# A change to a kernel

A Trainium2 kernel in Tile. Each change is traced through the code before it is run; then its result is given, and at the end why.

## The inputs

From the reference program:

~~~python
D_MODEL = 1024
BATCH = 1
SEQ = 512
DEPTH = 1
GRID_W = 64
HEAD_DIM = 64
NA_HEADS = 8
NA_KH_MAX = 8
NA_KW = 16
NA_QBLK = 16
NA_BAND = 2 * NA_KW
NA_W = NA_HEADS * HEAD_DIM
GQA_HEADS = 8
GQA_KV_HEADS = 2
GQA_QBLK = 128
ROPE_THETA = 10000.0
GQA_Q_W = GQA_HEADS * HEAD_DIM
GQA_KV_W = GQA_KV_HEADS * HEAD_DIM
MEM_TOKENS = 256
MEM_HEADS = 4
MEM_HEAD_DIM = 128
MEM_W = MEM_HEADS * MEM_HEAD_DIM
N_BRANCH = 3
BRANCH_WIDTH = 512
GATE_W = N_BRANCH * D_MODEL
IN_W = 3 * NA_W + GQA_Q_W + 2 * GQA_KV_W + MEM_W + GATE_W
N_EXPERTS = 16
EC_CAPACITY_FACTOR = 2
D_FF_EXPERT = 1024
LN_EPS = 1e-5
RMS_EPS = 1e-6
DN_ALPHA = (2 * DEPTH) ** 0.25
DN_BETA = (8 * DEPTH) ** -0.25
NEG_INF = -1e30
kernel_name = "hybrid_natten_gqa_mem_ec_moe_deepnorm"
_drawn_inputs = setup_inputs
def setup_inputs(seed: int = 0) -> dict:
    key = jax.random.key(seed)
    ks = jax.random.split(key, 20)
    def nrm(k, shape, scale):
        return jax.random.normal(k, shape, jnp.float32) * scale
    return {
        "x": nrm(ks[0], (BATCH, SEQ, D_MODEL), 1.0),
        "mem": nrm(ks[1], (BATCH, MEM_TOKENS, D_MODEL), 1.0),
        "w_in": nrm(ks[2], (DEPTH, D_MODEL, IN_W), D_MODEL ** -0.5),
        "b_gate": nrm(ks[3], (DEPTH, GATE_W), 0.1),
        "na_rpb": nrm(ks[4], (DEPTH, NA_HEADS, 2 * NA_KH_MAX - 1, 2 * NA_KW - 1), 0.05),
        "gqa_q_gain": 1.0 + nrm(ks[5], (DEPTH, HEAD_DIM), 0.1),
        "gqa_k_gain": 1.0 + nrm(ks[6], (DEPTH, HEAD_DIM), 0.1),
        "w_mem_kv": nrm(ks[7], (DEPTH, D_MODEL, 2 * MEM_W), D_MODEL ** -0.5),
        "w_branch": nrm(ks[8], (DEPTH, N_BRANCH, BRANCH_WIDTH, D_MODEL), BRANCH_WIDTH ** -0.5),
        "w_out": nrm(ks[9], (DEPTH, D_MODEL, D_MODEL), D_MODEL ** -0.5 * DN_BETA),
        "ln1_g": 1.0 + nrm(ks[10], (DEPTH, D_MODEL), 0.1),
        "ln1_b": nrm(ks[11], (DEPTH, D_MODEL), 0.02),
        "w_router": nrm(ks[12], (DEPTH, D_MODEL, N_EXPERTS), D_MODEL ** -0.5),
        "w_gate_up": nrm(ks[13], (DEPTH, N_EXPERTS, D_MODEL, 2 * D_FF_EXPERT), D_MODEL ** -0.5),
        "w_down": nrm(ks[14], (DEPTH, N_EXPERTS, D_FF_EXPERT, D_MODEL), D_FF_EXPERT ** -0.5 * DN_BETA),
        "ln2_g": 1.0 + nrm(ks[15], (DEPTH, D_MODEL), 0.1),
        "ln2_b": nrm(ks[16], (DEPTH, D_MODEL), 0.02),
    }
def setup_inputs(seed=0):
    import zlib
    import numpy as np
    out = dict(_drawn_inputs(seed))
    spreads = {}
    factors = {'b_gate': 8.0,
     'na_rpb': 26.693,
     'gqa_q_gain': 8.0,
     'gqa_k_gain': 8.0,
     'ln1_b': 2.799,
     'ln2_b': 2.869}
    for name, (base, spread) in spreads.items():
        noise = np.random.default_rng([zlib.crc32(name.encode()), seed]).standard_normal(out[name].shape)
        drawn = base * np.exp(spread * noise) if base else spread * noise
        out[name] = __import__('jax').numpy.asarray(drawn.astype(out[name].dtype))
    for name, factor in factors.items():
        out[name] = (out[name] * factor).astype(out[name].dtype)
    return out
~~~

## The kernel

This version passes the check below. Parts that the changes do not touch are left out, as marked.

~~~python
import math
from contextlib import ExitStack
import concourse.bass as bass
import concourse.tile as tile
from concourse import mybir
from concourse.masks import make_identity
from concourse._compat import with_exitstack
F32 = mybir.dt.float32
F32R = mybir.dt.float32r
F16 = mybir.dt.float16
I32 = mybir.dt.int32
AF = mybir.ActivationFunctionType
ALU = mybir.AluOpType
AX = mybir.AxisListType
PSUM = bass.MemoryType.PSUM
P = 128
D = 1024
S = 512
KD = 8
NT = 4
NEXP = 16
CAP = 64
DN_ALPHA = 2.0 ** 0.25
LN_EPS = 1e-5
RMS_EPS = 1e-6
# ... lines 26 to 32 stand in the diff
N_EARLY = 12
X_SCALE = 1024.0
A_SCALE = 16384.0
@with_exitstack
def layer_kernel(ctx: ExitStack, tc: tile.TileContext, xt, xn, first0, wu, bgate, rpb, gains, wrt,
                 lnp, lnt, wgu, wdn, csn, nmask, tri, iota, out, dbg=None):
    nc = tc.nc
    dbg = dbg or {}
    def dump(name, ap):
        if name in dbg:
            nc.sync.dma_start(dbg[name], ap)
    cp = ctx.enter_context(tc.tile_pool(name="cp", bufs=1))
    rp = ctx.enter_context(tc.tile_pool(name="rp", bufs=1))
    sp = ctx.enter_context(tc.tile_pool(name="sp", bufs=4))
    ps = ctx.enter_context(tc.tile_pool(name="ps", bufs=1, space=PSUM))
    ctx.enter_context(tc.manual_schedule())
    def R(tag, shape, name, dt=F32, bufs=None):
        return rp.tile(shape, dt, name=name, tag=tag, bufs=bufs)
    PS_BUFS = {"mm": 3, "S": 2, "T": 2, "Y": 1}
    class Halves:
        def __init__(self, a, b):
            self.t = (a, b)
        def __getitem__(self, ix):
            k = ix[1]
            if isinstance(k, slice):
                h = k.start // 4
                k = slice(k.start - 4 * h, k.stop - 4 * h)
            else:
                h, k = divmod(k, 4)
            return self.t[h][(ix[0], k) + tuple(ix[2:])]
    def RH(tag, name, dt=F32R):
        return Halves(*(R(tag + c, [P, 4, S], name + c, dt) for c in "ab"))
    def PB(tag, name, shape=(P, 512)):
        return ps.tile(list(shape), F32, name=name, tag=tag, bufs=PS_BUFS[tag])
    def small(shape, name, dt=F32, bufs=2):
        return sp.tile(shape, dt, name=name, tag=name, bufs=bufs)
    def hi_lo(hi, lo, src):
# ... lines 70 to 77 stand in the diff
            nc.vector.scalar_tensor_tensor(y, a, 1.5, y, op0=ALU.add, op1=ALU.mult)
    def rsqrt_col(var, scale):
        v, hv, y, a = (small([P, 1], n) for n in ("rq_v", "rq_h", "rq_y", "rq_a"))
        nc.gpsimd.tensor_scalar(v, var, scale, LN_EPS, op0=ALU.mult, op1=ALU.add)
        nc.gpsimd.tensor_scalar(hv, v, -0.5, None, op0=ALU.mult)
        nc.gpsimd.tensor_scalar(y.bitcast(I32), v.bitcast(I32), -0.5, RSQRT_SEED, op0=ALU.mult, op1=ALU.add)
        for _ in range(3):
            nc.gpsimd.tensor_scalar(a, y, hv, y, op0=ALU.mult, op1=ALU.mult)
            nc.gpsimd.tensor_scalar(y, a, 1.5, y, op0=ALU.add, op1=ALU.mult)
        return y
    twins = {}
    def twin(tag, dt=F32):
        if tag not in twins:
            twins[tag] = [R(tag, [P, 2, 1024], f"{tag}_twin", dt), 0]
        t = twins[tag]
        t[1] += 1
        return t[0][:, (t[1] - 1) % 2]
    def hi_tile(i):
        if i % 3 == 2:
            return R("hi3", [P, 1024], f"whi{i}", F32R)
        return R("hi", [P, 1024], f"whi{i}", F32R, bufs=2)
    class Stream:
        AHEAD_DMA = 2
        def __init__(self):
            self.nd = 0
            self.ns = 0
            self.used = 0
            self.raw = {}
            self.hl = {}
        def _dma(self):
            i = self.nd
            if 2 <= i < 10:
                if i % 2 == 0:
                    self.wide = R(("A7", "A8", "B0", "B1")[i // 2 - 1], [P, 2, 1024], f"raw{i}")
                t = self.wide[:, i % 2]
            else:
                t = twin("raw")
            nc.sync.dma_start(t, wu[i])
            self.raw[i] = t
# ... lines 117 to 119 left out
        def _split(self):
# ... lines 121 to 123 left out
            raw = self.raw.pop(i)
            if i == N_UNITS - 1:
                both = R("A7", [P, 2, 1024], "wlast", F32R)
                hi, lo = both[:, 0], both[:, 1]
            else:
                hi = hi_tile(i)
                lo = lo_tile(i)
            hi_lo(hi, lo, raw)
            self.hl[i] = (hi, lo)
# ... lines 133 to 144 left out
    def lo_tile(i):
        if i % 3 == 2:
            return R("lo2", [P, 1024], f"wlo{i}", F32R)
        return twin("lo", F32R)
    after = {}
    ws = Stream()
    fr = [R(t, [P, 2, 768], f"first{j}") for j, t in enumerate(("A2", "Ma"))]
    fh = [R(t, [P, 2, 768], f"firsth{j}", F32R) for j, t in enumerate(("A3", "E0"))]
    fl = [R(t, [P, 2, 768], f"firstl{j}", F32R) for j, t in enumerate(("A4", "Mb"))]
# ... lines 154 to 162 left out
    xh = RH("G0", "xh")
    xl = RH("G1", "xl")
    xr = [R("A0", [P, 4, S], "xr0"), R("A1", [P, 4, S], "xr1")]
# ... lines 166 to 183 left out
    warm = PB("Y", "warm")
    for _ in range(9):
        nc.tensor.matmul(warm[:, :P], ident, ident, start=True, stop=True)
    consts = R("oh", [P, 504], "consts")
# ... lines 188 to 197 left out
    iota_t = cp.tile([P, CAP], F32, name="iota_t")
    nc.sync.dma_start(iota_t, iota)
    wr_t = cp.tile([P, KD, NEXP], F32, name="wr_t")
    nc.sync.dma_start(wr_t, wrt)
    lnT = cp.tile([P, 5, KD], F32, name="lnT")
# ... lines 203 to 205 left out
    gT = cp.tile([P, KD], F32, name="gT")
# ... lines 207 to 213 left out
    def t_unit(acc, u, rh, rl):
        h = u[0].rearrange("p (k c) -> p k c", k=KD)
        lo = u[1].rearrange("p (k c) -> p k c", k=KD)
        t_piece(acc, lambda k: h[:, k], lambda k: lo[:, k], rh, rl, KD)
    def n_chunk(acc, us, ah, al, m, hooks={}):
        c = slice(m * P, (m + 1) * P)
        for k in range(KD):
            hooks.get(k, lambda: None)()
            h = us[k // 4][0].rearrange("p (k c) -> p k c", k=4)[:, k % 4]
            lo = us[k // 4][1].rearrange("p (k c) -> p k c", k=4)[:, k % 4]
            nc.tensor.matmul(acc, ah[:, k, c], h, start=(k == 0), stop=False)
            nc.tensor.matmul(acc, ah[:, k, c], lo, start=False, stop=False)
            nc.tensor.matmul(acc, al[:, k, c], h, start=False, stop=(k == KD - 1))
    def first_unit(acc):
        for i in range(4):
# ... lines 229 to 231 left out
            for k in ks:
                nc.tensor.matmul(acc, first_part(fh, k, 512, P), meml[:, k], start=False, stop=False)
                nc.tensor.matmul(acc, first_part(fl, k, 512, P), memh[:, k], start=False, stop=(k == KD - 1))
    ST = {}
    def g_mem():
# ... lines 237 to 240 left out
        qm = R("A2", [P, 4, S], "qmT")
        ST.update(mkT=mk, mv=mv, qmT=qm)
        def k_item(h):
            u, = ws.take()
            ws.prefetch()
            acc = PB("mm", f"mk{h}")
# ... lines 247 to 254 left out
        def q_item(h):
            u, = ws.take()
            ws.prefetch()
            acc = PB("mm", f"qm{h}")
            t_unit(acc, u, xh, xl)
            yield
            nc.scalar.activation(qm[:, h], acc, AF.Copy, scale=1.0 / math.sqrt(128.0))
        def v_item(q):
            us = ws.take(2)
            for m in range(2):
                acc = PB("mm", f"mv{q}{m}")
# ... lines 266 to 278 left out
    def rope_stages(q, zs, nh, which):
# ... lines 280 to 285 left out
        ss = small([P, n], f"ss{n}", bufs=1)
        rs = small([P, n], f"rs{n}", bufs=1)
        def s1():
            nc.scalar.activation(sq, z, AF.Square)
        def s2():
            nc.vector.tensor_reduce(ss, sq, axis=AX.X, op=ALU.add)
            nc.vector.tensor_scalar(ss, ss, 1.0 / 64.0, RMS_EPS, op0=ALU.mult, op1=ALU.add)
            rsqrt(rs, ss, small([P, n], f"sh{n}", bufs=1), small([P, n], f"sa{n}", bufs=1))
        def s3():
            nc.vector.tensor_tensor(z, z, rs[:, :, None].to_broadcast([P, n, 64]), op=ALU.mult)
            nc.vector.tensor_tensor(z, z, gain_t[:, which, None, :].to_broadcast([P, n, 64]), op=ALU.mult)
        def s4():
# ... lines 298 to 301 left out
            cb = csn_t[:, :, 0, None, :].to_broadcast([P, NT, nh, 32])
            sb = csn_t[:, :, 1, None, :].to_broadcast([P, NT, nh, 32])
# ... lines 304 to 306 left out
            for i, op in enumerate((ALU.subtract, ALU.add)):
                nc.gpsimd.tensor_tensor(d2[:, :, :, :, i], t2[:, :, :, :, i], u2[:, :, :, :, i], op=op)
        def heads_T(pair):
            tp = PB("mm", f"rT{q}{pair}", (P, NT, P))
# ... lines 311 to 314 left out
        def sk():
            tp = heads_T(0)
            for g in range(2):
# ... lines 318 to 320 left out
                for o in (0, 64):
                    nc.vector.tensor_tensor(klo[o:o + 64, g], src, khh[o:o + 64, g].bitcast(F32), op=ALU.subtract)
        def sq_(pair):
            hp = 2 * (q - 1) + pair
            tp = heads_T(pair)
            for h in range(2):
# ... lines 327 to 331 left out
                nc.vector.tensor_tensor(d[lb:lb + 64], src, d[hb:hb + 64].bitcast(F32), op=ALU.subtract)
# ... lines 333 to 336 left out
    def g_gqa():
        kk = R("A7", [P, 4, S], "kk", F32R)
        b1t = R("B1", [P, 2, 1024], "vgt")
        vg = b1t[:, 0, :512].rearrange("p (m f) -> p m f", m=NT)
        ST.update(khh=kk[:, 0:2], klo=kk[:, 2:4], vg=vg, qs=(R("A4", [P, 4, S], "qs0", F32R), R("A8", [P, 4, S], "qs1", F32R)),
                  rope=(R("VS", [P, 1024], "ropesq"), b1t[:, 1]), zr=R("B0", [P, 2, 1024], "ropeout"))
        for q in range(3):
            us = ws.take(2)
            zs = ST["A5" if q % 2 else "A6"][:, 1, :512 if q == 0 else 1024].rearrange("p (m c) -> p m c", m=NT)
            for m in range(NT):
                acc = PB("mm", f"gq{q}{m}")
# ... lines 348 to 356 left out
    def g_na_v():
        v = R("B0", [P, NT, S], "v_na")
        ST["v_na"] = v
        for q in range(2):
            us = ws.take(2)
            for m in range(NT):
                acc = PB("mm", f"nv{q}{m}")
# ... lines 364 to 371 left out
    def gate_piece(g, j, dst):
        u, = ws.take()
        ws.prefetch()
        acc = PB("mm", f"gate{g}{j}")
        t_unit(acc, u, xh, xl)
        return lambda: nc.scalar.activation(dst, acc, AF.Tanh, bias=bg_t[:, g * 8 + j:g * 8 + j + 1], scale=0.5)
    def proj_piece(u, jj, yh, yl, nm):
        acc = PB("mm", nm)
        h = u[0].rearrange("p (k c) -> p k c", k=4)[:, :, jj * P:(jj + 1) * P]
        lo = u[1].rearrange("p (k c) -> p k c", k=4)[:, :, jj * P:(jj + 1) * P]
        t_piece(acc, lambda k: h[:, k], lambda k: lo[:, k], yh, yl, 4)
        return acc
    def g_branch(g, first, pre=None):
        if first:
            ST["macc"] = RH("M", "macc", F32)
        macc = ST["macc"]
        for jp in range(4):
# ... lines 389 to 397 left out
            for jj in range(2):
# ... lines 399 to 403 left out
                else:
                    tmp = R("tmp", [P, S], f"tm{g}{j}", bufs=2)
                    nc.vector.scalar_tensor_tensor(tmp, th[jj], 1.0, acc, op0=ALU.add, op1=ALU.mult)
                    nc.gpsimd.tensor_tensor(macc[:, j], macc[:, j], tmp, op=ALU.add)
            if pre:
                yield from pre(jp)
    def g_na_qk(hp):
        if hp == 0:
            ST["nqk"] = R("A0", [P, 4, S], "nqk", F32R)
            ST["nklo"] = R("A1", [P, 2, S], "nklo", F32R)
        st, klo = ST["nqk"], ST["nklo"]
        for i in range(2):
            u, = ws.take()
            ws.prefetch()
            acc = PB("mm", f"nqk{hp}{i}")
            t_unit(acc, u, xh, xl)
            yield
            for h in range(2):
# ... lines 422 to 424 left out
                if i == 0:
                    q = st[:, h]
                    nc.scalar.activation(q[hb:hb + 64], src, AF.Copy, scale=0.125)
                    nc.vector.scalar_tensor_tensor(q[lb:lb + 64], src, 0.125, q[hb:hb + 64].bitcast(F32),
                                                   op0=ALU.mult, op1=ALU.subtract)
                else:
# ... lines 431 to 433 left out
                    for o in (hb, lb):
                        nc.vector.tensor_tensor(klo[o:o + 64, h], src, k[o:o + 64].bitcast(F32), op=ALU.subtract)
    def g_na_gates():
        sg = [R("A4", [P, 4, S], "sg0"), R("A7", [P, 4, S], "sg1")]
# ... lines 438 to 442 left out
    def recip_norm(pt, sm, heads):
        rc = small([P, 2], "rc")
# ... lines 445 to 447 left out
    class MemUnit:
# ... lines 449 to 455 left out
        def soft(self):
            self.p = twin("P")[:, :512].rearrange("p (h c) -> p h c", h=2)
            nm = small([P, 2], "nm")
            self.sm = small([P, 2], "sm")
            nc.vector.tensor_reduce(nm, self.s, axis=AX.X, op=ALU.max, negate=True)
# ... lines 461 to 469 left out
        def tev(self):
            self.pt = twin("PT")[:, :512].rearrange("p (k c) -> p k c", k=4)
            nc.vector.tensor_copy(self.pt, self.t)
        def PV(self):
            self.y = PB("Y", f"my{self.hp}{self.m}", (P, 2, P))
# ... lines 475 to 479 left out
        def yev(self):
            yh, yl = ST["y2"]
            d = (slice(None), slice(2 * self.hp, 2 * self.hp + 2), slice(self.m * P, (self.m + 1) * P))
            hi_lo(yh[d], yl[d], self.y)
    class GqaUnit:
        def __init__(self, hp, m):
            self.hp, self.m = hp, m
        def S(self):
            self.s = []
            for h in range(2):
                g = self.hp // 2
                tok = slice(self.m * P, (self.m + 1) * P)
                q = ST["qs"][g][:, 2 * (self.hp % 2) + h, tok]
# ... lines 493 to 496 left out
        def soft(self):
            self.p = twin("P").rearrange("p (h c) -> p h c", h=2)
            self.sm = small([P, 2], "sm")
            nm = small([P, 2], "nm")
            for h in range(2):
                nc.vector.tensor_reduce(nm[:, h:h + 1], self.s[h], axis=AX.X, op=ALU.max, negate=True)
# ... lines 503 to 513 left out
        def tev(self):
            self.pt = twin("PT").rearrange("p (h k c) -> p h k c", h=2, k=4)
            nc.vector.tensor_copy(self.pt[:, 0], self.t[0])
            nc.scalar.copy(self.pt[:, 1], self.t[1])
        def PV(self):
            self.y = PB("Y", f"gy{self.hp}{self.m}")
# ... lines 520 to 524 left out
        def yev(self):
            yh, yl = ST["y1"]
            d = (slice(None), self.hp, slice(self.m * P, (self.m + 1) * P))
            hi_lo(yh[d], yl[d], self.y[:, :P])
    def na_bias(hp):
# ... lines 530 to 536 left out
        bm = R("A8" if hp % 2 == 0 else "B1", [P, 2, 3, 256], f"bm{hp}")
        for ty in range(3):
            for h in range(2):
                nc.gpsimd.tensor_tensor(
                    bm[:, h, ty].rearrange("p (b r c) -> p r b c", b=4, r=8),
                    bf[:, h, :, 16 - 8 * ty:48 - 8 * ty].rearrange("p r (b c) -> p r b c", b=4),
                    mask_t[:, ty, None, :].to_broadcast([P, 8, 32]).rearrange("p r (b c) -> p r b c", b=4),
                    op=ALU.add)
        ST[f"bm{hp}"] = bm
    class NaUnit:
# ... lines 547 to 560 left out
        def soft(self):
            self.p = twin("P").rearrange("p (h i c) -> p h i c", h=2, i=2)
            nm = small([P, 2, 2], "nm4")
            self.sm = small([P, 2, 2], "sm4")
            bm = ST[f"bm{self.hp}"]
            for h in range(2):
                nc.vector.tensor_tensor(self.p[:, h], self.s[h], bm[:, h, self.cp2:self.cp2 + 2], op=ALU.add)
                nc.vector.tensor_reduce(nm[:, h], self.p[:, h], axis=AX.X, op=ALU.max, negate=True)
# ... lines 569 to 571 left out
        def norm(self):
            rc = small([P, 2, 2], "rc4")
# ... lines 574 to 583 left out
        def tev(self):
            self.pt = twin("PT").rearrange("p (h k c) -> p h k c", h=2, k=4)
            nc.vector.tensor_copy(self.pt[:, 0], self.t[0])
            nc.scalar.copy(self.pt[:, 1], self.t[1])
        def PV(self):
            self.y = PB("Y", f"ny{self.id}", (P, 2, 256))
# ... lines 590 to 600 left out
        def yev(self):
            yh, yl = ST["y0"]
            d = (slice(None), self.hp, slice(2 * self.cp2 * P, 2 * (self.cp2 + 1) * P))
# ... lines 604 to 634 left out
    at = Attn()
    def run(gen, every=0.0, delay=0):
        acc = -every * delay
# ... lines 638 to 644 left out
    class Ring:
        def __init__(self):
            self.order = []
            for e in range(NEXP):
# ... lines 649 to 652 left out
                self.order += [("gu", e, k) for k in range(lead, KD)]
            self.order += [("dn", NEXP - 1, k) for k in range(4)]
            self.first = list(RING)
            self.again = [t for t in RING if t not in ONCE]
# ... lines 657 to 659 left out
        def load(self):
# ... lines 661 to 668 left out
            if tag in PAIRED:
                t = [R(g, [P, D], f"{kind}{e}_{k}_{j}") for j, g in enumerate(PAIRED[tag])]
# ... lines 671 to 680 left out
        def upto(self, n):
            while self.n < min(n, len(self.order)):
                self.load()
        def more(self, limit):
            self.upto(min(limit, self.n + 1))
        def get(self, *key):
            return self.t.pop(key)
        def done(self, *key):
# ... lines 689 to 691 left out
            self.upto(len(self.first) + self.freed)
    ring = Ring()
    for i in range(7):
        after[N_UNITS - 14 + i] = [lambda: ring.more(7)]
    run(g_mem())
    dump("mkT", ST["mkT"])
    ST["y2"] = (R("A0", [P, 4, S], "ymh", F32R), R("A1", [P, 4, S], "yml", F32R))
    at.add([MemUnit(hp, m) for hp in range(2) for m in range(NT)])
# ... lines 700 to 702 left out
    ST["y1"] = (R("A2", [P, 4, S], "ygh", F32R), R("A3", [P, 4, S], "ygl", F32R))
    at.add([GqaUnit(hp, m) for hp in range(4) for m in range(NT)])
# ... lines 705 to 709 left out
    at.add([NaUnit(0, i) for i in range(2)])
# ... lines 711 to 723 left out
    pos = rt[:, 1].rearrange("p (m e) -> p m e", m=NT)
    cnt = rt[:, 2:4].rearrange("p a (m e) -> p m a e", m=NT)
    st_all = rt[:, 5:7].rearrange("p a b -> p (a b)")[:, :96].rearrange("p (m q s) -> p m q s", m=NT, q=4)
    ones_f = rt[:, 7:9].rearrange("p a b -> p (a b)")
    nc.gpsimd.memset(ones_f, 1.0)
    lgA = rt[:, 9].rearrange("p (m e) -> p m e", m=NT)
    rb = rt[:, 10][:, :NEXP]
    wsum = rt[:, 10][:, NEXP:3 * NEXP].rearrange("p (a e) -> p a e", a=2)
    ones_h = cp.tile([P, P], F16, name="ones_h")
    nc.gpsimd.memset(ones_h, 1.0)
    wg_t = rt[:, 2:4].rearrange("p a (k e) -> p (a k) e", e=NEXP)
    wb_t = rt[:, 0:2].rearrange("p a (k e) -> p (a k) e", e=NEXP)
    wps = []
    def router_scale():
        for i, w in enumerate((wg_t, wb_t)):
            nc.vector.tensor_tensor(w, wr_t, lnT[:, i, :, None].to_broadcast([P, KD, NEXP]), op=ALU.mult)
            nc.vector.tensor_reduce(wsum[:, i], w.rearrange("p k e -> p e k"), axis=AX.X, op=ALU.add)
    def router_sums():
        wps.append(PB("mm", "wps")[:, :2 * NEXP])
        nc.tensor.matmul(wps[0], ones_f, wsum.rearrange("p a e -> p (a e)"), start=True, stop=True)
    def router_centre():
        nc.vector.tensor_copy(rb, wps[0][:, NEXP:])
        nc.vector.scalar_tensor_tensor(wg_t, wps[0][:, None, :NEXP].to_broadcast([P, KD, NEXP]), -1.0 / D, wg_t,
                                       op0=ALU.mult, op1=ALU.add)
    bg.extend([lambda: None, router_scale, lambda: None, router_sums, router_centre])
    run(g_na_gates(), 1.0)
# ... lines 750 to 757 stand in the diff
        for jp in range(4):
            u, = ws.take()
            ws.prefetch()
            for jj in range(2):
                j = 2 * jp + jj
                acc = proj_piece(u, jj, *ST["y0"], f"pr0{j}")
                yield
# ... lines 765 to 777 stand in the diff
    def load_x1(h):
        X1.append(R("M" + "ab"[h], [P, 2, D], f"x1{h}"))
        nc.sync.dma_start(X1[h], xn[:, 2 * h:2 * h + 2])
    def x1(m):
        return X1[m // 2][:, m % 2]
    for i, f in enumerate((lambda: load_x1(0), lambda: load_x1(1), lambda: ring.more(8), lambda: ring.more(9),
                           lambda: ring.more(10))):
        after[N_UNITS - 5 + i] = [f]
    run(g_na_proj())
    a01 = R("t", [48, P], "a01", bufs=2)
    a23 = R("t", [48, 64 + P], "a23", bufs=2)
    nc.gpsimd.memset(a01, 0.0)
    nc.gpsimd.memset(a23, 0.0)
    top = cp.tile([48, 64], F32, name="top")
    XT, LG = {}, {}
    mvs, rs_v, rs_h, rs_y, rs_a, nmx, sme, rce = (
        small([P, NT, 2] if n == "mv" else [P, NT], "r_" + n, bufs=1) for n in ("mv", "v", "h", "y", "a", "nm", "sm", "rc"))
    def r_transpose(m, k0, n=4):
        t = R("tmp", [P, n, P], f"x1T{m}{k0}", bufs=2)
        tp = PB("T", f"x1t{m}{k0}", (P, n, P))
        for j in range(n):
            k = k0 + j
            nc.tensor.transpose(tp[:, j], x1(m)[:, k * P:(k + 1) * P], ident)
            XT[m, k] = t[:, j]
        nc.scalar.copy(t, tp)
    def r_logits(m, k0, n=4):
        if k0 in (0, 4):
            LG[m] = PB("mm", f"lg{m}{k0}")
# ... lines 806 to 816 left out
    def row_scale(ms, nq):
        c = slice(ms[0], ms[-1] + 1)
# ... lines 819 to 821 left out
        v, hv, y, a = rs_v[:, c], rs_h[:, c], rs_y[:, c], rs_a[:, c]
# ... lines 823 to 825 left out
        nc.vector.tensor_scalar(hv, v, -0.5, None, op0=ALU.mult)
        yield
        for i in range(3):
            if len(ms) == 1:
                nc.vector.tensor_scalar(a, y, hv, y, op0=ALU.mult, op1=ALU.mult)
                yield
                nc.vector.tensor_scalar(y, a, 1.5, y, op0=ALU.add, op1=ALU.mult)
            else:
                nc.vector.tensor_tensor(a, y, y, op=ALU.mult)
                nc.vector.tensor_tensor(a, a, hv, op=ALU.mult)
# ... lines 836 to 838 left out
    def affinity(ms):
# ... lines 840 to 843 left out
        c = slice(ms[0], ms[-1] + 1)
        nc.vector.tensor_reduce(nmx[:, c], lgA[:, c], axis=AX.X, op=ALU.max, negate=True)
        for m in ms:
            nc.scalar.activation(ex[m], lgA[:, m], AF.Exp, bias=nmx[:, m:m + 1], accum_out=sme[:, m:m + 1])
        yield
        nc.vector.reciprocal(rce[:, c], sme[:, c])
        for m in ms:
            nc.vector.scalar_tensor_tensor(aff[:, m], ex[m], rce[:, m:m + 1], ones_f[:, :NEXP], op0=ALU.mult, op1=ALU.mult)
        yield
    def r_back(m):
        ap = PB("Y", f"ap{m}")
        nc.tensor.transpose(ap[:NEXP, :P], aff[:, m], ident)
        p = 32 * (m % 2)
        nc.scalar.copy(a01[p:p + NEXP] if m < 2 else a23[p:p + NEXP, 64:], ap[:NEXP, :P])
    nb_t, r13 = (small([P, NT], n, bufs=1) for n in ("lnnb", "lnr13"))
    def norm_cols(ms):
        c = slice(ms[0], ms[-1] + 1)
        nc.gpsimd.tensor_scalar(r13[:, c], rs_y[:, c], X_SCALE, None, op0=ALU.mult)
        for m in ms:
            nc.gpsimd.tensor_scalar(nb_t[:, m:m + 1], mvs[:, m, 0:1], r13[:, m:m + 1], -1.0, op0=ALU.mult, op1=ALU.mult)
    def x1_norm(m):
        nc.scalar.activation(x1(m), x1(m), AF.Identity, bias=nb_t[:, m:m + 1], scale=r13[:, m:m + 1])
        nc.scalar.copy(XH[:, m], x1(m))
        for h in range(2):
            c = slice(h * 512, h * 512 + 512)
            nc.gpsimd.tensor_tensor(XL[:, m, c], x1(m)[:, c], XH[:, m, c], op=ALU.subtract)
# ... lines 870 to 881 stand in the diff
        ws.prefetch(2)
        for m in range(NT):
            wo_part(accs[m], m, u, kp, 0, 512, kp == 3)
            if kp == 3:
                wo_evac(m, accs[m], 0, 512, 0)
                if m:
                    r_transpose(m - 1, 0)
                if m > 1:
                    r_logits(m - 2, 0)
# ... lines 891 to 897 stand in the diff
            hooks.get(kp, lambda: None)()
            wo_part(acc[:, :n], m, us[kp], kp, c, n, kp == 3)
        wo_evac(m, acc, 512 + c, n, q)
    def rounds(src, lead, dst, back):
        for r in range(8):
            win = src[:, lead - 8 * (r + 1) if lead else 0:]
            b = 56 - 8 * r if back else 8 * r
            t = dst[:, b:b + 8]
            nc.vector.max(out=t, in_=win)
            yield
            if r < 7:
                nc.vector.match_replace(out=win, in_to_replace=t, in_values=win, imm_value=-1.0)
                yield
    def steps(*gens):
        for g in gens:
            next(g, None)
    def all_of(g):
        for _ in g:
            pass
    def then(*fs):
        return lambda: [f() for f in fs]
    def keep_warm(n):
        warm2 = PB("T", "warm2")
        for _ in range(n):
# ... lines 922 to 957 left out
    ring.upto(len(RING))
# ... lines 959 to 962 left out
    nc.vector.scalar_tensor_tensor(rev, rev, 1.0, top[:NEXP], op0=ALU.mult, op1=ALU.max)
    cut = small([NEXP, 1], "cut", bufs=1)
    nc.vector.tensor_reduce(cut, rev, axis=AX.X, op=ALU.min)
    dg = cp.tile([NEXP, NEXP], F32, name="dg")
    nc.scalar.activation(dg, ident[:NEXP, :NEXP], AF.Copy, scale=cut)
    thp = PB("S", "thp")
    nc.tensor.matmul(thp[:, :NEXP], ones_f[:NEXP], dg, start=True, stop=True)
    keep_warm(1)
    msk = cp.tile([P, NT, 2, NEXP], F16, name="msk")
    thb = thp[:, None, :NEXP].to_broadcast([P, NT, NEXP])
    nc.vector.tensor_tensor(msk[:, :, 0], aff, thb, op=ALU.is_gt)
    nc.vector.tensor_tensor(msk[:, :, 1], aff, thb, op=ALU.is_equal)
    cnp = PB("S", "cnp", (P, NT, 2, NEXP))
    for m in range(NT):
        for k in range(NT):
            nc.tensor.matmul(cnp[:, m].rearrange("p a e -> p (a e)"), tri_t[:, k, m * P:(m + 1) * P],
                             msk[:, k].rearrange("p a e -> p (a e)"), start=(k == 0), stop=False)
        for k in range(NT):
            nc.tensor.matmul(cnp[:, m, 1], ones_h, msk[:, k, 0], start=False, stop=(k == NT - 1))
    keep_warm(4)
    nc.vector.tensor_tensor(cnt, cnp, msk, op=ALU.mult)
    nc.vector.tensor_tensor(pos, cnt[:, :, 0], cnt[:, :, 1], op=ALU.add)
    aff3 = cp.tile([P, NT, NEXP, 3], F16, name="aff3")
    id16 = cp.tile([P, P], F16, name="id16")
# ... lines 987 to 1038 stand in the diff
        if ks[0] == 0:
            GU[e] = (PB("S", f"g{e}"), PB("T", f"u{e}"))
        for k in ks:
            w = ring.get("gu", e, k)
            xs = XS[qd][k // 4][:, k % 4, i * CAP:(i + 1) * CAP]
            for b in range(2):
                for hf in range(2):
                    nc.tensor.matmul(GU[e][b][hf * 64:hf * 64 + 64], xs,
                                     w[b][:, hf * 512:hf * 512 + 512],
                                     start=(k == 0), stop=(k == KD - 1))
            ring.done("gu", e, k)
    def act_h(e):
        g, u = GU.pop(e)
        th = R("t", [P, 512], f"tg{e}", bufs=2)
        h = R("t", [P, 512], f"h{e}", bufs=2)
        HT[e] = h
        nc.scalar.activation(th, g, AF.Tanh, scale=0.5)
        nc.vector.scalar_tensor_tensor(th, th, 1.0, g, op0=ALU.add, op1=ALU.mult)
        nc.vector.scalar_tensor_tensor(h, th, GW[e // 4][:, e % 4:e % 4 + 1], u, op0=ALU.mult, op1=ALU.mult)
    def h_transpose(e):
        h = HT[e]
        tp = PB("mm", f"ht{e}", (P, 4, P))
        for c in range(4):
            nc.tensor.transpose(tp[:, c], h[:, c * P:(c + 1) * P], ident)
        t = R("tmp", [P, 4, P], f"hT{e}", bufs=2)
        HT[e] = t
        nc.vector.tensor_copy(t, tp)
    def products(e, y, first):
        hT = HT.pop(e)
        for k in range(4):
            w = ring.get("dn", e, k)
# ... lines 1070 to 1075 left out
            ring.done("dn", e, k)
    def down(e):
        y = PB("Y", f"y{e}")
        products(e, y, True)
        pr, ep = divmod(e, 2)
        if ep == 0:
            both = R("lo", [P, 2, D], f"y{pr}", F32R)
            YP[pr] = (both[:, 0], both[:, 1])
        yh, yl = YP[pr]
        r = slice(ep * 64, ep * 64 + 64)
        for o in range(2):
            c = slice(o * 512, (o + 1) * 512)
            hi_lo(yh[r, c], yl[r, c], y[o * 64:o * 64 + 64])
    GT = {}
    def slots_T(pr):
        qd, h = divmod(pr, 2)
        gp = PB("mm", f"gT{pr}", (P, NT, P))
        for m in range(NT):
            nc.tensor.matmul(gp[:, m], OH[qd][:, m, h * P:(h + 1) * P], id16, start=True, stop=True)
        g = R("tmp", [P, NT, P], f"GT{pr}", F32R, bufs=2)
        GT[pr] = g
        nc.scalar.copy(g, gp)
    ACC = {}
    def acc_of(m):
        if m // 2 not in ACC:
            ACC[m // 2] = R("G1a" if m < 2 else "G1b", [P, 2, D], f"acc{m // 2}")
        return ACC[m // 2][:, m % 2]
    def ln_row(row, h, nm):
        bc = PB("mm", nm)
        for j in range(4):
            r = 8 * row + 4 * h + j
            pick = id32[:, r:r + 1].to_broadcast([32, P])
# ... lines 1108 to 1112 left out
    def residual():
        nc.scalar.copy(id32, ident[:32, :32])
        hi_lo(lnh, lnl, lnr)
        for h in range(2):
            c = slice(h * 512, (h + 1) * 512)
            a = []
            for mp in range(2):
                acc_of(2 * mp)
                a.append(ACC[mp][:, :, c])
                nc.vector.tensor_tensor(a[mp], XH[:, 2 * mp:2 * mp + 2, c], XL[:, 2 * mp:2 * mp + 2, c], op=ALU.add)
                yield
            g = ln_row(0, h, f"r1g{h}")[:, None, :].to_broadcast([P, 2, 512])
# ... lines 1125 to 1128 left out
            b = ln_row(1, h, f"r1b{h}")[:, None, :].to_broadcast([P, 2, 512])
# ... lines 1130 to 1135 left out
    def combine(pr):
# ... lines 1137 to 1139 left out
        for i in range(2 * NT):
            m, o = divmod(i, 2)
            c = slice(o * 512, (o + 1) * 512)
            cb = PB("mm", f"cb{pr}{m}{o}")
# ... lines 1144 to 1155 left out
    HALVES = [(slice(o * 64, o * 64 + 64), slice(o * 512, o * 512 + 512)) for o in range(2)]
    def last_tables():
# ... lines 1158 to 1162 left out
        for i, (wide, folded) in enumerate((("g2", "gB"), ("b2", "bB"))):
# ... lines 1164 to 1170 left out
        for h in range(2):
            c = slice(h * 64, h * 64 + 64)
            nc.vector.tensor_tensor(ST["pair"][:, c], ids[0], ids[1], op=ALU.add)
            nc.vector.tensor_tensor(ST["diff"][:, c], ids[h], ids[1 - h], op=ALU.subtract)
        low, half, base = (small([P, 1], n, bufs=1) for n in ("rowlow", "rowhalf", "rowbase"))
        junk = ST["junk"][:, :64]
        nc.vector.scalar_tensor_tensor(junk, ST["pair"][:, :64], 1.0, iota_t, op0=ALU.mult, op1=ALU.mult, accum_out=low)
# ... lines 1178 to 1181 left out
        own = OH[3][:, :, 3 * CAP:]
        nc.vector.tensor_copy(ST["pick"], own)
        yield
        code = small([P, NT], "code", F16, bufs=1)
        for m in range(NT):
            nc.vector.tensor_scalar(code[:, m:m + 1], base, 8.0, 2.0 * m - 8.0, op0=ALU.mult, op1=ALU.add)
        at = PB("mm", "rowat")
# ... lines 1189 to 1192 left out
        ST["rowat"] = small([P, 1], "rowat_i", I32, bufs=1)
        nc.vector.tensor_tensor(ST["rowat"], at[:, :1], half, op=ALU.add)
        ST["eps2"] = small([P, 2], "eps2", bufs=1)
        nc.vector.memset(ST["eps2"][:, 0:1], 0.0)
        nc.vector.memset(ST["eps2"][:, 1:2], LN_EPS)
    class Rows:
        def __init__(self):
            self.sums, self.sq = (small([P, 2, NT], n, bufs=1) for n in ("l2sum", "l2sq"))
            self.nm, self.v, self.hv, self.y, self.a = (small([P, NT], n, bufs=1) for n in ("l2nm", "l2v", "l2h", "l2y", "l2a"))
        def slots(self):
            gp = PB("mm", "gTe", (P, NT, P))
            own = OH[(E - 1) // 4][:, :, (E - 1) % 4 * CAP:(E - 1) % 4 * CAP + CAP]
            for m in range(NT):
                for r, _ in HALVES:
                    nc.tensor.matmul(gp[r, m], own[:, m], id16, start=True, stop=True)
            self.g = R("tmp", [P, NT, P], "GTe", F32R, bufs=2)
            nc.scalar.copy(self.g, gp)
        def down(self):
            y = PB("Y", f"y{E - 1}")
            products(E - 1, y, True)
            self.yy = R("lo", [P, 2, D], "ye", F32R)[:, 0]
            for r, c in HALVES:
                hi_lo(self.yy[0:64, c], self.yy[64:128, c], y[r])
        def combine(self, m):
            for o, (_, c) in enumerate(HALVES):
                cb = PB("mm", f"cbe{m}{o}")
                nc.tensor.matmul(cb, self.g[:, m], self.yy[:, c], start=True, stop=True)
                a = acc_of(m)[:, c]
                nc.vector.scalar_tensor_tensor(a, a, 1.0, cb, op0=ALU.mult, op1=ALU.add, accum_out=self.sums[:, o, m:m + 1])
            nm = self.nm[:, m:m + 1]
            nc.gpsimd.tensor_scalar(nm, self.sums[:, 0, m:m + 1], self.sums[:, 1, m:m + 1], -1.0 / D, op0=ALU.add, op1=ALU.mult)
            for o, (_, c) in enumerate(HALVES):
                nc.scalar.activation(ST["junk"], acc_of(m)[:, c], AF.Square, bias=nm, accum_out=self.sq[:, o, m:m + 1])
        def take(self, m):
            for r, c in HALVES:
                nc.tensor.matmul(ST["fin"][r], ST["pick"][:, m], acc_of(m)[:, c], start=(m == 0), stop=False)
        def centre(self, m):
            x = acc_of(m)
            nc.vector.scalar_tensor_tensor(x, x, self.nm[:, m:m + 1], ST["g2"], op0=ALU.add, op1=ALU.mult)
# ... lines 1232 to 1238 stand in the diff
            nc.sync.dma_start(out[:, m], x)
    def last_rows():
        fin = ST["fin"]
        t, d = PB("T", "lastst")[:, :2], PB("Y", "lastd")[:, :1]
        nc.tensor.matmul(t, ST["pair"], ST["eps2"], start=True, stop=False)
        products(E, fin, False)
        st = small([P, 6], "l3s", bufs=1)
        mv = small([P, 2], "l3mv", bufs=1)
        v, hv, y, a = (small([P, 1], n, bufs=1) for n in ("l3v", "l3h", "l3y", "l3a"))
        x = R("t", [P, 512], "lastx", bufs=2)
        nc.vector.bn_stats(st, fin)
        nc.vector.bn_aggr(mv, st)
        nc.tensor.matmul(d, ST["diff"], mv[:, 0:1], start=True, stop=True)
        nc.tensor.matmul(t, ST["pair"], mv, start=False, stop=True)
        nc.vector.tensor_scalar(v, d, d, t[:, 1:2], op0=ALU.mult, op1=ALU.add)
        nc.scalar.activation(y, v, AF.Sqrt)
        nc.vector.scalar_tensor_tensor(x, fin, t[:, 0:1], ST["gB"], op0=ALU.subtract, op1=ALU.mult)
        nc.vector.tensor_scalar(hv, v, -0.5, None, op0=ALU.mult)
        nc.vector.reciprocal(y, y)
        nc.vector.tensor_scalar(a, y, y, hv, op0=ALU.mult, op1=ALU.mult)
        nc.vector.tensor_scalar(y, a, 1.5, y, op0=ALU.add, op1=ALU.mult)
        nc.vector.scalar_tensor_tensor(x, x, y, ST["bB"], op0=ALU.mult, op1=ALU.add)
# ... lines 1261 to 1268 stand in the diff
        if e == 0:
            for k in range(KD):
# ... lines 1271 to 1276 stand in the diff
            if e == 12:
                side = last_tables()
            for k in range(4):
                if k == 3:
                    h_transpose(e - 1)
                    if e % 2 and e > 1:
                        combine((e - 3) // 2)
                gate_up(e, (k,))
                steps(side, side)
            if e == 12:
                all_of(side)
            down(e - 1)
            if e % 2:
                slots_T(e // 2)
            if e % 4 == 3:
# ... lines 1292 to 1298 stand in the diff
            gate_up(e, (0,))
            h_transpose(e - 1)
            down(e - 1)
            rows = Rows()
            rows.slots()
            gate_up(e, (1, 2))
            combine(e // 2 - 1)
            gate_up(e, tuple(range(3, KD)))
        else:
            gate_up(e, (0,))
            h_transpose(e - 1)
            rows.down()
            gate_up(e, (1,))
            ST["fin"] = PB("S", "fin")
            for m in range(NT):
                rows.combine(m)
                gate_up(e, (m + 2,))
# ... lines 1316 to 1331 stand in the diff
def _perm(a):
    return a.reshape(8, 8, 8, -1).swapaxes(0, 1).reshape(512, -1)
def _down_slots(w):
    import numpy as np
    return w.reshape(NEXP, 4, 2, 128, 1024).swapaxes(2, 3).reshape(NEXP, 4, 128, 2048)
def _prep(inp):
    import numpy as np
    f = np.float32
    x = np.asarray(inp["x"])[0]
    xp = _perm(x)
    w_in = np.asarray(inp["w_in"])[0]
    w_mem = np.asarray(inp["w_mem_kv"])[0]
    w_br = np.asarray(inp["w_branch"])[0]
    w_out = np.asarray(inp["w_out"])[0]
    def tu(w, c):
        return w[:, c:c + 128].reshape(8, 128, 128).swapaxes(0, 1).reshape(128, 1024)
    def nu(w, c, h):
        return w[h * 512:(h + 1) * 512, c:c + 256].reshape(4, 128, 256).swapaxes(0, 1).reshape(128, 1024)
    def wide(w, c, kp):
        return w[kp * 256:(kp + 1) * 256, c:c + 512].reshape(2, 128, 512).swapaxes(0, 1).reshape(128, 1024)
    def pu(g, jp):
        return w_br[g][:, jp * 256:(jp + 1) * 256].reshape(4, 128, 256).swapaxes(0, 1).reshape(128, 1024)
    gate = lambda g, j: tu(w_in, 2816 + g * 1024 + j * 128)
    mk = lambda h: [tu(w_mem, h * 128)]
    mv = lambda q: [nu(w_mem, 512 + q * 256, h) for h in range(2)]
# ... lines 1357 to 1382 left out
    for ty in range(3):
        v = -8 * ty + np.arange(32)[None, :]
        lo = s - 8
        lo = np.maximum(lo, 0) if ty == 0 else (np.minimum(lo, 0) if ty == 2 else lo)
        ok = (v >= lo[:, None]) & (v < lo[:, None] + 16)
# ... lines 1388 to 1427 left out
~~~

## The check

Each version is built for the chip and then run in the instruction-level simulator with its race detector on. The run must end, and the outputs must be finite and agree with the reference within bounds. A version can fail by a data race, a semaphore race, a deadlock, NaN or inf, wrong values, a read of memory that it has not written, or a refusal by the build. The simulator fills memory that was never written with NaN and refuses most reads of bytes that still belong to an earlier tile. Tile gives a tile its slot at its first write; tiles of one tag take their slots in the order in which the code first writes them, while other ready work may be reordered; a deadlock over slots is found when the kernel is built.

## Change 1, to the kernel above

~~~diff
--- before.py
+++ after.py
@@ -26,7 +26,7 @@
 NEG = -1e30
 RSQRT_SEED = float(0x5F3759DF)
 N_UNITS = 74
-RING = ("E0", "A2", "A3", "A0", "A1", "B0", "B1", "A8", "P", "PT", "A4", "raw", "G0a", "G0b", "A7", "G1a", "G1b", "lo", "X", "Ma", "Mb",
+RING = ("E0", "A2", "A3", "A0", "A1", "B0", "B1", "A8", "P", "PT", "A4", "raw", "G0a", "G0b", "G1a", "G1b", "A7", "lo", "X", "Ma", "Mb",
         "VS")
 ONCE = ("G1a", "G1b", "lo")
 PAIRED = {"X": ("lo2", "hi3")}
@@ -70,8 +70,12 @@
         nc.scalar.copy(hi, src)
         nc.vector.tensor_tensor(lo, src, hi.bitcast(F32), op=ALU.subtract)
     def rsqrt(y, v, hv, a):
+        rsqrt_seed(y, v, hv)
+        rsqrt_steps(y, hv, a)
+    def rsqrt_seed(y, v, hv):
         nc.vector.tensor_scalar(y.bitcast(I32), v.bitcast(I32), -0.5, RSQRT_SEED, op0=ALU.mult, op1=ALU.add)
         nc.vector.tensor_scalar(hv, v, -0.5, None, op0=ALU.mult)
+    def rsqrt_steps(y, hv, a):
         for _ in range(3):
             nc.vector.tensor_tensor(a, y, y, op=ALU.mult)
             nc.vector.tensor_tensor(a, a, hv, op=ALU.mult)
@@ -750,8 +754,7 @@
     at.drain()
     dump("ynh", ST["y0"][0].bitcast(F32))
     dump("macc", ST["macc"])
-    mh = RH("G0", "mh")
-    ml = RH("G1", "ml")
+    mhl = [R(t, [P, 2, KD, P], f"mhl{m}", F32R) for m, t in enumerate(("G0a", "G0b", "G1a", "G1b"))]
     macc = ST["macc"]
     def g_na_proj():
         late = []
@@ -765,13 +768,16 @@
                 tmp = R("tmp", [P, S], f"tm0{j}", bufs=2)
                 nc.vector.scalar_tensor_tensor(tmp, ST["sg"][j // 4][:, j % 4], 1.0, acc, op0=ALU.add, op1=ALU.mult)
                 nc.vector.tensor_tensor(tmp, tmp, macc[:, j], op=ALU.add)
-                nc.scalar.activation(mh[:, j], tmp, AF.Copy, scale=0.5)
+                for m in range(NT):
+                    nc.scalar.activation(mhl[m][:, 0, j], tmp[:, m * P:(m + 1) * P], AF.Copy, scale=0.5)
                 late.append((j, tmp))
                 if j:
                     lo_part(*late.pop(0))
         lo_part(*late.pop(0))
     def lo_part(j, tmp):
-        nc.vector.scalar_tensor_tensor(ml[:, j], tmp, 0.5, mh[:, j].bitcast(F32), op0=ALU.mult, op1=ALU.subtract)
+        for m in range(NT):
+            nc.vector.scalar_tensor_tensor(mhl[m][:, 1, j], tmp[:, m * P:(m + 1) * P], 0.5, mhl[m][:, 0, j].bitcast(F32),
+                                           op0=ALU.mult, op1=ALU.subtract)
     tri_t = R("VS", [P, NT, S], "tri_t", F16)
     nc.scalar.dma_start(tri_t, tri)
     X1 = []
@@ -870,12 +876,11 @@
     XH, XL = (R(t, [P, NT, D], f"x{t}", F16) for t in ("A5", "A6"))
     def wo_part(acc, m, u, kp, c, n, last):
         h, lo = (x.rearrange("p (k c) -> p k c", k=2) for x in u)
-        tok = slice(m * P, (m + 1) * P)
         for k in range(2):
             kk = 2 * kp + k
-            nc.tensor.matmul(acc, mh[:, kk, tok], h[:, k, c:c + n], start=(kk == 0), stop=False)
-            nc.tensor.matmul(acc, mh[:, kk, tok], lo[:, k, c:c + n], start=False, stop=False)
-            nc.tensor.matmul(acc, ml[:, kk, tok], h[:, k, c:c + n], start=False, stop=(kk == KD - 1))
+            nc.tensor.matmul(acc, mhl[m][:, 0, kk], h[:, k, c:c + n], start=(kk == 0), stop=False)
+            nc.tensor.matmul(acc, mhl[m][:, 0, kk], lo[:, k, c:c + n], start=False, stop=False)
+            nc.tensor.matmul(acc, mhl[m][:, 1, kk], h[:, k, c:c + n], start=False, stop=(kk == KD - 1))
     accs = [PB(("mm", "mm", "mm", "Y")[m], f"wo{m}") for m in range(NT)]
     for kp in range(4):
         u, = ws.take()
@@ -891,7 +896,7 @@
     us = ws.take(2)
     ws.prefetch(2)
     us += ws.take(2)
-    ring.upto(N_EARLY + 2)
+    ring.upto(N_EARLY + 4)
     def w_rest(m, c, n, q, hooks={}):
         acc = PB("S", f"woc{m}{c}")
         for kp in range(4):
@@ -987,52 +992,56 @@
     nc.scalar.copy(id16, ident)
     dump("pos", pos)
     OH, XS, GW = {}, {}, {}
-    def onehot(qd):
-        OH[qd] = oh = R("oh", [P, NT, 256], f"oh{qd}", F16)
+    FOUR = (0, 4)
+    def onehot(qd, part=FOUR):
+        if qd not in OH:
+            OH[qd] = R("oh", [P, NT, 256], f"oh{qd}", F16)
+        oh, (a, b) = OH[qd], part
         for m in range(NT):
-            nc.vector.tensor_tensor(oh[:, m].rearrange("p (e s) -> p e s", e=4),
-                                    iota_t[:, None, :CAP].to_broadcast([P, 4, CAP]),
-                                    pos[:, m, 4 * qd:4 * qd + 4, None].to_broadcast([P, 4, CAP]), op=ALU.is_equal)
+            nc.vector.tensor_tensor(oh[:, m, a * CAP:b * CAP].rearrange("p (e s) -> p e s", e=b - a),
+                                    iota_t[:, None, :CAP].to_broadcast([P, b - a, CAP]),
+                                    pos[:, m, 4 * qd + a:4 * qd + b, None].to_broadcast([P, b - a, CAP]), op=ALU.is_equal)
     def split_aff():
         a, b = (R("t", [P, NT * NEXP], n, bufs=2).rearrange("p (m e) -> p m e", m=NT) for n in ("affs", "affr"))
         nc.scalar.activation(aff3[:, :, :, 0], aff, AF.Copy, scale=A_SCALE)
         nc.vector.scalar_tensor_tensor(a, aff, A_SCALE, aff3[:, :, :, 0], op0=ALU.mult, op1=ALU.subtract)
         nc.scalar.copy(aff3[:, :, :, 1], a)
         nc.vector.scalar_tensor_tensor(aff3[:, :, :, 2], a, 1.0, aff3[:, :, :, 1], op0=ALU.mult, op1=ALU.subtract)
-    def gather(qd):
-        oh = OH[qd]
-        xs = [R("hi", [P, 4, 256], f"xs{qd}{j}", bufs=2) for j in range(2)]
-        XS[qd] = xs
+    def gather(qd, part=FOUR):
+        oh, (a, b) = OH[qd], part
+        if qd not in XS:
+            XS[qd] = [R("hi", [P, 4, 256], f"xs{qd}{j}", bufs=2) for j in range(2)]
+            GW[qd] = small([P, 4], "gw", bufs=2)
+        xs, gw, sl = XS[qd], GW[qd], slice(a * CAP, b * CAP)
         for f in range(KD):
-            g = PB("mm", f"ga{qd}{f}")[:, :256]
+            g = PB("mm", f"ga{qd}{a}{f}")[:, sl]
             c = slice(f * P, (f + 1) * P)
             for m in range(NT):
-                nc.tensor.matmul(g, XH[:, m, c], oh[:, m], start=(m == 0), stop=False)
+                nc.tensor.matmul(g, XH[:, m, c], oh[:, m, sl], start=(m == 0), stop=False)
             for m in range(NT):
-                nc.tensor.matmul(g, XL[:, m, c], oh[:, m], start=False, stop=(m == NT - 1))
-            dst = xs[f // 4][:, f % 4]
+                nc.tensor.matmul(g, XL[:, m, c], oh[:, m, sl], start=False, stop=(m == NT - 1))
+            dst = xs[f // 4][:, f % 4, sl]
             if f % 2:
                 nc.scalar.activation(dst, g, AF.Identity, bias=lnT[:, 1, f:f + 1], scale=gT[:, f:f + 1])
             else:
                 nc.vector.tensor_scalar(dst, g, gT[:, f:f + 1], lnT[:, 1, f:f + 1], op0=ALU.mult, op1=ALU.add)
             yield
-        if qd == 0:
+        if qd == 0 and a == 0:
             split_aff()
-        GW[qd] = gw = small([P, 4], "gw", bufs=2)
-        gps = PB("Y", f"gw{qd}")
-        for i in range(0, 4, 2):
+        gps = PB("Y", f"gw{qd}{a}")
+        for i in range(a, b, 2):
             gp = gps[:, 3 * i:3 * i + 6]
             for m in range(NT):
                 nc.tensor.matmul(gp, oh[:, m, i * CAP:(i + 2) * CAP],
                                  aff3[:, m, 4 * qd + i:4 * qd + i + 2].rearrange("p e a -> p (e a)"),
                                  start=(m == 0), stop=(m == NT - 1))
-        for i in range(0, 4, 2):
+        for i in range(a, b, 2):
             gp = gps[:, 3 * i:3 * i + 6]
             for j in range(2):
-                for b in (0, 64):
-                    nc.vector.tensor_reduce(gw[b:b + 64, i + j:i + j + 1], gp[j * 64:j * 64 + 64, 3 * j:3 * j + 3],
+                for r in (0, 64):
+                    nc.vector.tensor_reduce(gw[r:r + 64, i + j:i + j + 1], gp[j * 64:j * 64 + 64, 3 * j:3 * j + 3],
                                             axis=AX.X, op=ALU.add)
-        nc.vector.tensor_scalar(gw, gw, 0.5 / A_SCALE, None, op0=ALU.mult)
+        nc.vector.tensor_scalar(gw[:, a:b], gw[:, a:b], 0.5 / A_SCALE, None, op0=ALU.mult)
     GU, HT, YP = {}, {}, {}
     def gate_up(e, ks):
         qd, i = divmod(e, 4)
@@ -1232,7 +1241,7 @@
         def spread(self):
             nc.vector.tensor_tensor(self.v, self.sq[:, 0], self.sq[:, 1], op=ALU.add)
             nc.vector.tensor_scalar(self.v, self.v, 1.0 / D, LN_EPS, op0=ALU.mult, op1=ALU.add)
-            rsqrt(self.y, self.v, self.hv, self.a)
+            rsqrt_seed(self.y, self.v, self.hv)
         def finish(self, m):
             x = acc_of(m)
             nc.vector.scalar_tensor_tensor(x, x, self.y[:, m:m + 1], ST["b2"], op0=ALU.mult, op1=ALU.add)
@@ -1261,8 +1270,8 @@
         nc.gpsimd.indirect_dma_start(out.rearrange("p m (h n) -> (p m h) n", h=2),
                                      bass.IndirectOffsetOnAxis(ap=ST["rowat"], axis=0), x, None,
                                      bounds_check=2 * S - 1, oob_is_err=False)
-    onehot(0)
-    g0 = gather(0)
+    onehot(0, (0, 2))
+    g0 = gather(0, (0, 2))
     steps(g0, g0, g0)
     side = iter(())
     for e in range(NEXP):
@@ -1271,6 +1280,8 @@
                 gate_up(0, (k,))
                 steps(g0)
             all_of(g0)
+            onehot(0, (2, 4))
+            side = gather(0, (2, 4))
         elif e < NEXP - 2:
             if e == 2:
                 side = residual()
@@ -1292,7 +1303,7 @@
                 onehot(e // 4 + 1)
             for k in range(4, KD):
                 gate_up(e, (k,))
-                if e == 2:
+                if e <= 2:
                     steps(side, side)
             all_of(side)
         elif e == NEXP - 2:
@@ -1316,16 +1327,15 @@
                 rows.take(m)
             for m in range(NT):
                 rows.centre(m)
-            rows.spread()
-            rows.finish(0)
-            rows.finish(1)
             gate_up(e, (6, 7))
         act_h(e)
         if e % 4 == 3 and e < NEXP - 1:
             all_of(gather(e // 4 + 1))
-    rows.finish(2)
+    rows.spread()
     h_transpose(NEXP - 1)
-    rows.finish(3)
+    rsqrt_steps(rows.y, rows.hv, rows.a)
+    for m in range(NT):
+        rows.finish(m)
     warm_s = small([P, 1], "warm_s", bufs=1)
     nc.scalar.activation(warm_s, ST["eps2"][:, 1:2], AF.Sqrt)
     last_rows()
~~~

### Trace

1. The hunks in order.
 - RING: "A7" moves behind "G1a", "G1b".
 - `rsqrt` is split into `rsqrt_seed` and `rsqrt_steps`.
 - `mh`/`ml` (halves of G0, G1 as [P,4,S]) become four tiles `mhl[m]` of [P,2,KD,P] F32R on G0a, G0b, G1a, G1b.
 - `g_na_proj` and `lo_part` write per-m slices.
 - `wo_part` reads `mhl[m]`.
 - `ring.upto(N_EARLY + 2)` becomes `+ 4`, that is 14 to 16.
 - `onehot` and `gather` take an expert range `part`; the tile, XS and GW are made once per qd.
 - `spread` does only the seed; steps and finishes move behind the last expert's `act_h`.
 - Expert 0 starts with part (0,2); part (2,4) becomes `side`, stepped when e <= 2.

2. Sizes. `mhl[m]` holds 2*8*128*4 = 8192 bytes per partition; the old half held 4*512*4 = 8192. Tags G0a..G1b keep their size, and no pool grows. The gather's PSUM tile is still a full bank from PB.

3. RING order and slots. Indices: E0 0, A2 1, A3 2, A0 3, A1 4, B0 5, B1 6, A8 7, P 8, PT 9, A4 10, raw 11, G0a 12, G0b 13, G1a 14, G1b 15, A7 16, lo 17, X 18, Ma 19, Mb 20, VS 21. `upto(14)` formerly loaded up to G0b; `upto(16)` now loads through G1b. The call stands after the first-column loop, while `w_rest` still reads `mhl` afterwards. Question: does the ring's first write to G0a..G1b wait for later reads of `mhl`, and deadlock or overwrite?

4. A new tile on a one-slot tag gets its slot at first write, and the old tile is released after all its accessors. Is a read of `mhl[m]` after a newer tile's first write traced? The old code already loaded G0a and G0b (mh's two halves, all tokens, kk 0..7) at this point with A7 earlier: order then was ... raw, G0a, G0b, A7, G1a, G1b, so indices 12 and 13 were G0a and G0b, exactly mh. In the old code mh was read by `w_rest` after that line. Release depends on all accessors, including those traced later, so the load waits on the sync queue until `w_rest` finishes with that tile. The loads are on weights only; `w_rest` needs units `us`, all four of which are taken before (`us = ws.take(2)`, `ws.prefetch(2)`, `us += ws.take(2)`), so no needed load lies behind. New: four loads wait, each on one m's `w_rest` chunks. The waits fall on the DMA queue. Does anything before the end of `w_rest` need a later DMA of that queue? x1 loads were hooked to units N_UNITS-5 and N_UNITS-4, both prior. `ring.upto(len(RING))` follows further down. If the order of `w_rest` is m-major or not, it still ends without a ring tile.

5. A7 formerly preceded G1a. A7 holds `wlast` (unit 73) used by `us[3]`, in `w_rest` until its end. With A7 now at index 16 it is loaded by `ring.upto(len(RING))`, after `w_rest`. G1a, G1b are released at m=2, 3. First writes are in code order in each tag. ONCE excludes G1a, G1b, lo from `again`; `again` derives from RING, so its order moves A7 only relative to tags not in it. `acc_of` takes G1a/G1b in `residual` at e == 2: its first write needs the ring tile in G1a (order index 14) consumed. The ring order of items now gives G1a item 14 and G1b item 15 instead of 15 and 16. Those are consumed earlier than before, so the wait is shorter. `rotation`: the first 22 items go to `first`, then item 22+j reuses `again[j]`; `done` frees by count (`self.freed`), with its body left out. In `again`, the position of A7 is item 14-th place: E0..G0b (14), A7, X, Ma... same list as formerly, since G1a/G1b dropped. So `again[14]`=A7, freed when item 16 is done, whereas formerly item 14. With tag ONCE counted by left-out lines 689 to 691, `freed` presumably skips ONCE tags; items 14 and 15 are done without freeing, then 16 frees A7. Consistent in FIFO order either way.

6. mhl writes and reads. For j 0..7, all four m get [:,0,j] from `tmp[:, m*P:(m+1)*P]`, [P,128] to [P,128]. lo_part writes [:,1,j] for every m one j late, and the final pop handles j=7. `wo_part` reads [:,0,kk] and [:,1,kk], kk 0..7, so all written. `h[:,k,c:c+n]` unchanged. tmp has two buffers: late j's tmp is read by lo_part after j+1's; j+2 writes the slot afterwards. Same as before. First write of mhl waits on release of xh/xl (G0, G1), last read by `g_na_gates` and earlier; those end before `g_na_proj`. ScalarE writing an F32R output and `.bitcast(F32)` on the subtract input match the former forms. Start-flag chains are unaltered.

7. `row_scale` etc. are untouched. Any other use of `mh`, `ml`? Printed lines show none; dumps in left-out lines cannot be seen.

8. `onehot(0,(0,2))`: columns 0..127 of the tile, viewed e=2, s=64; pos[:,m,0:2]. `onehot(0,(2,4))`: columns 128..255, pos 2:4. It writes OH[0] after the first gather's reads of disjoint columns. For qd>0 the default gives full width. OH is tag "oh" bufs=1; qd 1's first write at `onehot(1)` in e%4==3 (e=3). It needs all OH[0] readers done: both parts of `gather(0)`, `slots_T(0)` at e==1 and `slots_T(1)` at e==3, all issued before `onehot(1)`. slots_T(0) reads columns 0..127, written before the loop, slots_T(1) 128..255, written at e=0.

9. Gather part (0,2): g = bank[:, 0:128], `sl` [P,128]; oh[:,m,sl] 128 columns; dst xs[f//4][:, f%4, 0:128]. Part (2,4): g [:,128:256]. The bias path is unchanged. gps: part (0,2) loop i=0 only, gp [:,0:6]; oh columns 0..127 give 128 output partitions; gw[:,0:2] reduces: r 0/64, i+j = 0,1. Part (2,4): i=2, gp [:,6:12], oh columns 128..255, gw[:,2:4]. The renamed loop variable `r` avoids clobbering `b`, which the slice `gw[:, a:b]` uses. Default: i=0,2, as formerly. Two groups in one bank each start and end in succession: fine.

10. split_aff runs in part (0,2) only, once, ahead of the first read of aff3. Its tag "t" tiles with act_h unaffected. GW "gw" bufs=2, allocated at first gather resume; qd alternates.

11. Timing of part (2,4). After e=0: `all_of(g0)`, `onehot(0,(2,4))`, `side = gather(...)`; nothing run. act_h(0) reads GW[0][:,0:1], written. e=1: the branch e < NEXP-2. Printed loop: for k in range(4): h_transpose at k=3; `steps(side, side)` after each gate_up, 8 nexts for f=0..7; then down(0), slots_T(0); `for k in range(4,8): gate_up; if e<=2: steps(side,side); all_of(side)`. The 9th next runs the gw tail. `e == 2: side = residual()` replaces an exhausted generator. gate_up(1) reads XS columns 64..127: part one. gate_up(2) reads 128..191: written in e=1. act_h(2) reads GW col 2: written.

12. PSUM tags at e=1: gather's "mm" (3 buffers), with h_transpose(0) "mm", slots_T(0) "mm": each is evacuated soon after writing. Is an "mm" tile held open across a yield? g is evacuated before the yield. The Y tile `gw02` (bufs=1): down(0)'s y is first written at k end, before the f=8 tail of gather; y evacuated by hi_lo in `down(0)`. Order y0 then gw02, then y1 in e=2. No cycle: nothing in gw02 needs y1. But at e=1 step 8, `steps(side,side)` in k=3 performs f=6,7 only: each next goes to one yield, 8 yields. Fine; even otherwise Y tiles are sequential.

13. XS[0] tag "hi" bufs=2: both tiles first written by part one f=0 and f=4; xs1 tiles first written at e=3's gather(1), behind the last gate_up(3). act_h(3) and the gather match the earlier order. XS writes at columns 128.. while PE reads columns 0..127 of the same tile are disjoint, and Tile tracks accesses.

14. manual_schedule is on: program order per engine holds. At e=1, PE order gate_up(1,k) then gather matmuls; VectorE evacuates. VectorE's `onehot(0,(2,4))` precedes act_h(0)'s STTs; no dependency back. ScalarE at f odd evacuates after PE; the PE's h_transpose(0) needs act_h(0), earlier on both queues. No cycle.

15. Tail. `centre(m)` is in the e=15 branch; `spread` seeds y, v, hv after act_h(15). v reads sq[:,0],[:,1], written by rows.combine for all m. `rsqrt_steps(rows.y, rows.hv, rows.a)` matches its signature (y, hv, a), [P,4] all. finish(0..3) then read y. h_transpose(15) sits between: VectorE copies HT. finish's DMA writes all `out[:,m]`, then the indirect scatter in last_rows overwrites selected rows: DRAM WAW, traced by Tile on `out` as formerly for finish(3), which also preceded last_rows.

16. Does take(m) read acc before centre? `rows.take(m)` in its loop precedes centre: unchanged. Tag "tmp"/"t" use: h(15) in "t", `lastx` in "t" later: same order. PSUM: gate_up(15)(6,7) needs no finish. `fin` on S remains open through products(E): GU[15]'s g uses the other S buffer; unchanged.

17. Weighing. The riskiest new access is the ring load into G0a..G1b while `w_rest` still reads `mhl`; it closes because all four weight units are taken before `ring.upto(N_EARLY + 4)` and release waits on every reader. The remaining uncertainty lies in the left-out ring bookkeeping, with the A7 shift. The forecast is that the version passes.

Verdict before the run: it passes the check (chance of passing: 82 in 100).

### Result

The version deadlocked.

~~~text
DeadlockException: Deadlock detected!
Tile y0_5035 (needed by I-5036, InstTensorCopy from kernel.py::70) is waiting for a slot of tag 'lo' of pool 'rp' (bufs=1); all of that tag's slots are held by gu1_5_4651.
Tile gw02_5053 (needed by I-5054, InstMatmult from kernel.py::1035) is waiting for a slot of tag 'Y' of pool 'ps' (bufs=1); all of that tag's slots are held by y0_5014.
Tile dn2_1_0_5071 (needed by I-5073, InstDMACopy from kernel.py::680) is waiting for a slot of tag 'lo2' of pool 'rp' (bufs=1); all of that tag's slots are held by gu1_6_0_4653.
If the tiles on a line above must be live at the same time, raise bufs= for their tag or give some of them another tag.
  line 1433, in kernel: with tile.TileContext(nc) as tc:
~~~

## Trying a fix

Step 12 places the tail of the gather correctly behind `down(0)` but misses the cycle. The PSUM tile `gw02_5053` (tag 'Y') needs `y0_5014`, which `hi_lo` in `down(0)` must evacuate. That copy writes the other y0, `y0_5035`, on 'lo', held by the weight `gu1_5_4651`. Its reader is `gate_up(1, (5,))`. The four `steps(side, side)` of the first loop give eight nexts, so the ninth, after `gate_up(1, (4,))`, issues the `gw02` matmuls. TensorE keeps them ahead of `gate_up(1, (5,))`: a closed loop. Before the change `side` was empty at expert 1, and no 'Y' tile came between. The 'lo2' line is a consequence: `dn2_1_0_5071` waits for `gu1_6_0_4653`, read later still. The repair has to issue the tail before `down(0)`; finishing `side` there, as expert 12 already does, keeps the split gather and adds no slot.

~~~diff
--- before.py
+++ after.py
@@ -1295,5 +1295,5 @@
                 gate_up(e, (k,))
                 steps(side, side)
-            if e == 12:
+            if e in (1, 12):
                 all_of(side)
             down(e - 1)
~~~

With the tail before `down(0)`, `gw02` waits only for an earlier, evacuated Y tile, and VectorE reduces it before `y0` needs the bank. `gate_up(1, (5,))` then has only the `down(0)` products and `slots_T(0)` ahead, neither waiting on 'lo'. The eight feature steps are already issued, so PSUM counts stay the same. A second fault hidden by this one, in the ring's left-out lines or the late `finish` calls, is the remaining risk. Chance of passing: 86 in 100.

The patched version passed the check.

The patched version passed, so the run bears out the loop through "Y" and "lo"; it was not run on a chip. The patch cures the fault and gives up only the tail's place after `gate_up(1, (4,))`. The forecast's "has only the `down(0)` products and `slots_T(0)` ahead" is false: `gate_up(1, (4,))` also stands between the tail and `gate_up(1, (5,))`. It follows the tail in TensorE's program order, but needs none of its results and no "lo" slot. The try's "has to issue the tail before `down(0)`" is too strict: placed behind `gate_up(1, (5,))`, the tail would be out of this loop as well, though that order was not run.

## Why change 1 failed

The deciding rules are one slot for a tag with bufs=1, as "Y" and "lo" have here, and, under `manual_schedule`, program order on each engine. The slot holders come from the message, the order from the code.

The same wait for "lo" stood in `down(0)` before the change. It was harmless because no "Y" tile was written between `down(0)` and `gate_up(1, (5,))`; `slots_T(0)` uses "mm", so TensorE could go on to free "lo".

On a chip. The build stops while the instructions are being ordered, so no program exists and nothing reaches a chip.

The trace in hindsight. The forecast was wrong. Step 12 failed: "y evacuated by hi_lo in `down(0)`" and "No cycle: nothing in gw02 needs y1". It assumed that the evacuation could finish, without asking whether its destination, the "lo" slot, was free. Step 14's "No cycle" repeats this, and step 17 ranks the `mhl` reload as the riskiest place instead.

The code pointed to the cycle. RING has "lo" at index 17, before and after the change: eight `gu0` items, four `dn0` items and `gu1_0` to `gu1_4` precede `gu1_5`, if the ring follows the order of use. Step 11 counted the ninth step correctly, but it was not set against the pending `y0` evacuation.

To carry over. When a change places work that needs a slot of a tag whose slots are all held, check that one of the holding tiles can be released without anything that stands behind that work on its engine. Follow the release through its own waits: here the evacuation's destination slot was held by a tile whose last reader stood behind the moved work.
